# A change to a kernel

A Trainium2 kernel in raw Bass. Each change is traced through the code before it is run; then its result is given, and at the end why.

## The inputs

From the reference program:

~~~python
D_MODEL = 1024
BATCH = 1
SEQ = 1024
DEPTH = 1
CHUNK = 64
Q_BLOCK = 128
SB_HEADS = 8
SB_HEAD_DIM = 64
SB_WIDTH = SB_HEADS * SB_HEAD_DIM
HG_HEADS = 4
HG_HEAD_DIM = 128
HG_WIDTH = HG_HEADS * HG_HEAD_DIM
N_BRANCHES = 2
IN_COLS = 3 * SB_WIDTH + 4 * HG_WIDTH + N_BRANCHES * D_MODEL
N_EXPERTS = 64
TOP_K = 8
N_GROUPS = 8
TOPK_GROUPS = 4
EXPERT_DIM = 256
SHARED_DIM = 256
ROUTED_SCALE = 2.5
DISPATCH_BLOCK = 256
N_MOD = 6
EPS = 1e-6
kernel_name = 'chunk_causal_sb_hgrn2_moe_block'
_drawn_inputs = setup_inputs
def setup_inputs(seed: int = 0) -> dict:
    key = jax.random.key(seed)
    ks = jax.random.split(key, 22)
    f32 = jnp.float32
    L, D = DEPTH, D_MODEL
    def nrm(k, shape, scale):
        return jax.random.normal(k, shape, f32) * scale
    return {
        'x': nrm(ks[0], (BATCH, SEQ, D), 1.0),
        'c': nrm(ks[1], (BATCH, D), 1.0),
        'w_ada': nrm(ks[2], (L, D, N_MOD * D), 0.5 * D ** -0.5),
        'b_ada': nrm(ks[3], (L, N_MOD * D), 0.02),
        'norm1_g': 1.0 + nrm(ks[4], (L, D), 0.02),
        'w_in': nrm(ks[5], (L, D, IN_COLS), D ** -0.5),
        'sb_q_norm_g': 1.0 + nrm(ks[6], (L, SB_HEAD_DIM), 0.02),
        'sb_k_norm_g': 1.0 + nrm(ks[7], (L, SB_HEAD_DIM), 0.02),
        'hg_lb_logits': nrm(ks[8], (DEPTH + 1, HG_WIDTH), 0.1),
        'hg_norm_g': 1.0 + nrm(ks[9], (L, HG_HEAD_DIM), 0.02),
        'w_branch_sb': nrm(ks[10], (L, SB_WIDTH, D), SB_WIDTH ** -0.5),
        'w_branch_hg': nrm(ks[11], (L, HG_WIDTH, D), HG_WIDTH ** -0.5),
        'w_out': nrm(ks[12], (L, D, D), D ** -0.5),
        'norm2_g': 1.0 + nrm(ks[13], (L, D), 0.02),
        'w_router': nrm(ks[14], (L, D, N_EXPERTS), D ** -0.5),
        'router_bias': nrm(ks[15], (L, N_EXPERTS), 0.01),
        'w_e_gate': nrm(ks[16], (L, N_EXPERTS, D, EXPERT_DIM), D ** -0.5),
        'w_e_up': nrm(ks[17], (L, N_EXPERTS, D, EXPERT_DIM), D ** -0.5),
        'w_e_down': nrm(ks[18], (L, N_EXPERTS, EXPERT_DIM, D), EXPERT_DIM ** -0.5),
        'w_s_gate': nrm(ks[19], (L, D, SHARED_DIM), D ** -0.5),
        'w_s_up': nrm(ks[20], (L, D, SHARED_DIM), D ** -0.5),
        'w_s_down': nrm(ks[21], (L, SHARED_DIM, D), SHARED_DIM ** -0.5),
    }
def setup_inputs(seed=0):
    import zlib
    import numpy as np
    out = dict(_drawn_inputs(seed))
    spreads = {}
    factors = {'norm1_g': 4.263,
     'sb_q_norm_g': 23.255,
     'sb_k_norm_g': 25.587,
     'hg_lb_logits': 7.787,
     'hg_norm_g': 6.083,
     'norm2_g': 7.397,
     'router_bias': 5.227}
    for name, (base, spread) in spreads.items():
        noise = np.random.default_rng([zlib.crc32(name.encode()), seed]).standard_normal(out[name].shape)
        drawn = base * np.exp(spread * noise) if base else spread * noise
        out[name] = __import__('jax').numpy.asarray(drawn.astype(out[name].dtype))
    for name, factor in factors.items():
        out[name] = (out[name] * factor).astype(out[name].dtype)
    return out
~~~

## The kernel

This version passes the check below. Parts that the changes do not touch are left out, as marked.

~~~python
from contextlib import ExitStack
import concourse.bass as bass
import concourse.mybir as mybir
F32 = mybir.dt.float32
F32R = mybir.dt.float32r
BF16 = mybir.dt.bfloat16
I32 = mybir.dt.int32
U32 = mybir.dt.uint32
ALU = mybir.AluOpType
ACT = mybir.ActivationFunctionType
AX = mybir.AxisListType.X
P = 128
BANK = 512
EPS = 1e-6
RING = 6
LAG_S, LAG_O = 3, 3
BIG = 3.0e38
def build_program(nc, x, c, w_ada, b_ada, norm1_g, w_in, sb_q_norm_g, sb_k_norm_g, hg_lb_logits,
                  hg_norm_g, w_branch_sb, w_branch_hg, w_out, norm2_g, w_router, router_bias,
                  w_e_gate, w_e_up, w_e_down, w_s_gate, w_s_up, w_s_down, out):
    T, D = x.shape[1], x.shape[2]
    KD = D // P
    TT = T // P
    SBW, HGW = w_branch_sb.shape[1], w_branch_hg.shape[1]
    DH = sb_q_norm_g.shape[1]
    HEADS_HG = HGW // P
    PAIRS = SBW // P
    CH = 64
    NCH = T // CH
    NE, _, FE = w_e_gate.shape[1:]
    TOPK, NG = 8, 8
    GE = NE // NG
    TOPG = 4
    SCALE_R = 2.5
    NTILES = (T * TOPK + NE * (P - 1)) // P
    SLOT_TILES = P
    assert NTILES < SLOT_TILES and D == 1024 and T == 1024
    col = {"sq": 0, "sk": SBW, "v": 2 * SBW, "f": 3 * SBW, "i": 3 * SBW + HGW,
           "q": 3 * SBW + 2 * HGW, "g": 3 * SBW + 3 * HGW, "gs": 3 * SBW + 4 * HGW,
           "gh": 3 * SBW + 4 * HGW + D}
    ctx = ExitStack()
    with ctx:
        def sb(name, shape, dt=F32):
            return ctx.enter_context(nc.sbuf_tensor(name, shape, dt))
        def sem(name):
            return ctx.enter_context(nc.semaphore(name))
        def over(name, off, size, dt=F32R):
            with ExitStack() as freed:
                if off:
                    freed.enter_context(nc.sbuf_tensor(f"{name}_pad", [P, off], F32))
                return freed.enter_context(nc.sbuf_tensor(name, [P, size], dt))
        A_HT, A_O, A_QK, A_VI, A_HG, A_W = 0, 8192, 16384, 24576, 32768, 45056
        gu_parts = [over(f"gate_up_parts{b}", A, 8192) for b, A in enumerate((A_HG, A_O))]
        xg_hi_mem, xg_lo_mem = over("rows_high", A_HT + 2048, 2048), over("rows_low", A_W, 2048)
        gu_raw = [over(f"gate_up{b}", A_QK + 6144 * b, 4096, F32) for b in range(2)]
        arena = sb("arena", [P, 49152])
        def part(off, *shape, of=arena):
            n = 1
            for s in shape:
                n *= s
            flat = of[:, off:off + n]
            if len(shape) == 1:
                return flat
            names = "abcd"[:len(shape)]
            kw = {names[i]: shape[i] for i in range(1, len(shape))}
            return flat.rearrange(f"p ({' '.join(names)}) -> p {' '.join(names)}", **kw)
        hT = part(A_HT, KD, T)
        xt = part(A_O, TT, D)
        ada_w = [part(A_HG + 4096 * q, KD, BANK) if q < 3 else part(A_VI, KD, BANK) for q in range(4)]
        qT, kT = part(A_QK, PAIRS, T), part(A_QK + 4096, PAIRS, T)
        tok_w = {"i": part(A_QK, KD, BANK), "v": part(A_QK + 4096, KD, BANK)}
        tok_out = {"v": part(A_VI, TT, BANK), "i": part(A_VI + 4096, TT, BANK)}
        vtok, itok = tok_out["v"], tok_out["i"]
        chunk_w = [part(A_W + 1024 * r, KD, P) for r in range(4)]
        hgb = [{nm: part(A_HG + 6144 * b + 1024 * i, T) for i, nm in
                enumerate(("qs", "ks", "qg", "kl", "ktok", "sg"))} for b in range(2)]
        o_sb, o_hg = part(A_O, PAIRS, T), part(A_O + 4096, HEADS_HG, T)
        states = part(A_O, NCH, P)
        sc_hg = part(A_O + 2048, BANK)
        o_raw = part(A_O + 2560, T)
        a_e = [part(A_HG + 512 * r, BANK) for r in range(2)]
        a_nlk = [part(A_HG + 1024 + 512 * r, BANK) for r in range(4)]
        a_lb = [part(A_HG + 3072 + 512 * r, BANK) for r in range(4)]
        a_p = [part(A_HG + 5120 + 512 * r, BANK) for r in range(4)]
        a2_sum = [part(A_HG + 7168 + BANK * r, BANK) for r in range(2)]
        mod = part(A_HG + 8192, 4, D)
        gate1b, shift2b, scale2b, gate2b = (mod[:, i, :] for i in range(4))
        a2_w = part(A_W, KD, BANK)
        mg_w = [{"gs": part(A, KD, P), "gh": part(A + 1024, KD, P),
                 "bs": part(A + 2048, 4, P), "bh": part(A + 2560, 4, P)} for A in (A_W, A_HG)]
        mg_t = [[part(A_HG + 6144 + 1024 * r + 512 * i, BANK) for i in range(2)] for r in range(2)]
        mT = part(A_QK, KD, T)
        wo = part(A_VI, KD, D)
        x2 = part(A_HT, TT, D)
        g2b = part(A_W + 3072, D)
        h2row = [part(A_W + 1024 + 1024 * r, D) for r in range(2)]
        out_t = [part(A_W + 3072 + 512 * r, BANK) for r in range(2)]
        h2T = part(A_O, KD, T)
        ws_gu = part(A_HG, KD, 2 * FE)
        ws_d = part(A_HG + 4096, 2, D)
        a_sh = part(A_HG + 6144, 2, T)
        eqb = part(A_VI + 4096, TT, TOPK, NE)
        r_ = [part(A_W + 512 * i, TT, NE) for i in range(8)]
        r_sco, r_cho, r_cm, r_mask, r_gate, r_m8, r_sl, r_x = r_
        r_pm = part(A_VI + 4096, TT + 1, NE)
        e_gu = [part(0, KD, 2 * FE, of=gu_raw[b]) for b in range(2)]
        e_d = [part(A_QK + 6144 * b + 4096, 2, D) for b in range(2)]
        xg = [part(A_HT + 1024 * b, D) for b in range(2)]
        xg_hi = [part(1024 * b, KD, P, of=xg_hi_mem) for b in range(2)]
        xg_lo = [part(1024 * b, KD, P, of=xg_lo_mem) for b in range(2)]
        gu_hi = [part(0, KD, 2 * FE, of=g) for g in gu_parts]
        gu_lo = [part(4096, KD, 2 * FE, of=g) for g in gu_parts]
        e_s = [part(A_HT + 4096 + 256 * b, FE) for b in range(2)]
        e_a = [part(A_HT + 4608 + 256 * b, FE) for b in range(2)]
        e_aT = [part(A_HT + 5120 + 256 * b, 2, P) for b in range(2)]
        e_y = [part(A_HT + 6144 + 1024 * b, D) for b in range(2)]
        shb = part(A_VI + 4096, 2, BANK)
        ident, later, before, ones, blk = (sb(n, [P, P]) for n in ("ident", "later", "before", "ones", "blk"))
        causal = sb("causal", [P, CH])
        scanm = sb("scanm", [P, NCH, CH], BF16)
        tmp = sb("tmp", [P, 2 * T])
        T1, T2 = tmp[:, 0:T], tmp[:, T:2 * T]
        sqx = sb("sqx", [P, BANK])
        sq_t = [part(A_O + 3584, BANK), sqx[:, :]]
# ... lines 125 to 139 left out
        wr = T2[:, BANK:BANK + KD * NE].rearrange("p (k n) -> p k n", k=KD)
        tab = tmp[:, 0:2 * P].rearrange("p (i c) -> p i c", c=2)
        tabi = tmp[:, 256:256 + P].bitcast(I32)
        eid_i = tmp[:, 384:384 + P].bitcast(I32)
        need_i = tmp[:, 512:512 + P].bitcast(I32)
        gat_idx = [tmp[:, 640 + b:641 + b].bitcast(I32) for b in range(2)]
        sca_idx = [tmp[:, 642 + b:643 + b].bitcast(I32) for b in range(2)]
# ... lines 147 to 150 left out
        ps = [ctx.enter_context(nc.psum_tensor(f"ps{b}", [P, BANK], F32)) for b in range(8)]
        h2_d = nc.dram_tensor("h2_rows", (T, D), F32, kind="Internal").ap()
        tab_d = nc.dram_tensor("slot_table", (P * SLOT_TILES, 2), F32, kind="Internal").ap()
# ... lines 154 to 182 left out
        mask_ready, eid_ready = sem("mask_ready"), sem("eid_ready")
        eidtab_ready = sem("eidtab_ready")
        pay_ready, pad_out, scat_out, tab_in = sem("pay_ready"), sem("pad_out"), sem("scat_out"), sem("tab_in")
        tabi_ready = sem("tabi_ready")
        acc_half, acc_out, zero_ready = sem("acc_half"), sem("acc_out"), sem("zero_ready")
        ew_in = [[sem(f"ew_in{b}_{i}") for i in range(3)] for b in range(2)]
        staged = sem("indices_staged")
        pool_turn, sp_turn = sem("pool_turn"), sem("sp_turn")
        xg_zero = sem("xg_zeroed")
        xg_in = [sem(f"xg_in{b}") for b in range(2)]
        xt_ps, xt_hi, xt_lo = sem("xT_in_psum"), sem("xT_high_parts"), sem("xT_low_parts")
        w_hi, w_lo = sem("gate_up_high_parts"), sem("gate_up_low_parts")
        gu_ps, silu_sb, act_sb = sem("gate_up_in_psum"), sem("silu_done"), sem("act_done")
        at_ps, at_sb = sem("aT_in_psum"), sem("aT_in_sbuf")
        y_ps, y_sb = sem("y_in_psum"), sem("y_in_sbuf")
        y_out = [sem(f"y_out{b}") for b in range(2)]
        jobs, where = [], {}
        def job(*j):
            where[j] = len(jobs)
            jobs.append(j)
        job("ada")
        for half in range(2):
            for k in range(KD):
# ... lines 206 to 209 left out
        def proj(kind, cc, half):
            if half == 0:
                chunks.append((kind, cc))
            job("pj", kind, cc, half)
            if kind in ("sq", "sk"):
                pend.append(("qn", kind, cc, half))
                if len(pend) > 1:
                    job(*pend.pop(0))
        spare = [("pt", "v", t) for t in range(TT)] + [(kind, cc, half) for kind in ("sq", "sk")
                                                       for cc in range(PAIRS) for half in range(2)]
        def fill(count):
            for _ in range(count):
                if spare:
                    f = spare.pop(0)
                    if f[0] == "pt":
                        job(*f)
                    else:
                        proj(*f)
# ... lines 228 to 258 left out
        NS = len(steps)
# ... lines 260 to 296 left out
        def emptier(j):
            k = j[0]
            if k == "tr1":
                return "A" if j[1] % 2 else "V"
            if k == "pt":
                return "A" if j[2] % 2 else "V"
            if k == "mg":
                return "A" if j[1] in ("gs", "gh") else "V"
            if k == "o":
                return ""
            return "A" if k in ("pj", "oh", "tr2", "rt", "sg") else "V"
# ... lines 308 to 320 left out
        def bank(n):
            return ps[slot_of[n] % RING]
        def wait_emptied(eng, n):
            if emptier(jobs[n]) == "A":
                eng.wait_ge(act_evac, a_count[n + 1])
            else:
                eng.wait_ge(dve_evac, v_count[n + 1])
        def wait_filled(eng, *j):
            eng.wait_ge(filled, where[j] + 1)
        def bc(ap, shape):
            return ap.to_broadcast(shape)
# ... lines 332 to 335 left out
        def _(sp):
            def small(dst, src):
                sp.dma_start(dst, src).then_inc(small_in, 16)
# ... lines 339 to 372 left out
            def load_merge(dc):
                w = mg_w[dc % 2]
                for kind in ("gs", "gh"):
                    c0 = col[kind] + P * dc
                    sp.dma_start(w[kind], w_in_v[:, :, c0:c0 + P]).then_inc(mg_in[dc % 2], 16)
                for kind, src in (("bs", w_branch_sb), ("bh", w_branch_hg)):
                    sp.dma_start(w[kind], src[0].rearrange("(k p) n -> p k n", p=P)[:, :, P * dc:P * dc + P]
                                 ).then_inc(mg_in[dc % 2], 16)
# ... lines 381 to 404 left out
            sp.dma_start(out[T:T + P, :], zrow).then_inc(acc_out, 16)
            sp.wait_ge(eidtab_ready, 1)
            e_view = {0: w_e_gate[0].rearrange("e (p k) n -> p e k n", k=KD),
                      1: w_e_up[0].rearrange("e (p k) n -> p e k n", k=KD),
                      2: w_e_down[0].rearrange("e (p k) n -> p e k n", k=2)}
            def expert_of(i):
                return (sp.value_load(eid_i[0:1, bass.ds(i, 1)], min_val=0, max_val=NE - 1),
                        sp.value_load(need_i[0:1, bass.ds(i, 1)], min_val=0, max_val=1))
            def load(part_no, dst, e, need, b):
                src = e_view[part_no][:, bass.ds(e, 1), :, :].rearrange("p e k n -> p (e k) n")
                sp.dma_start(dst, src, cond=(need > 0)).then_inc(ew_in[b][part_no], 16)
            def load_gate_up(i, b, split=None):
                e, need = expert_of(i)
                if split is not None:
                    sp.wait_ge(w_lo, split)
                    sp.sem_inc(sp_turn, 1)
                load(0, e_gu[b][:, :, 0:FE], e, need, b)
                load(1, e_gu[b][:, :, FE:2 * FE], e, need, b)
            def load_down(i, b, read=None):
                e, need = expert_of(i)
                if read is not None:
                    sp.wait_ge(y_ps, read)
                    sp.sem_inc(sp_turn, 1)
                load(2, e_d[b], e, need, b)
            for b in range(2):
                load_gate_up(b, b)
                load_down(b, b)
            for t in range(TT):
                sp.wait_ge(acc_half, 2 * t + 2)
                sp.dma_start(out[P * t:P * t + P, :], x2[:, t, :]).then_inc(acc_out, 16)
            for b in range(2):
                load_gate_up(2 + b, b, 4 * (b + 1))
            with sp.Fori(0, NTILES // 2 - 1) as pair:
                i = 2 * pair
                for b in range(2):
                    load_gate_up(i + (b + 4), b, 4 * i + (4 * b + 12))
                    load_down(i + (b + 2), b, 2 * i + (2 * b + 2))
            load_down(NTILES - 1, 0, 2 * NTILES - 4)
            for b in range(2):
                for part_no in range(3):
                    tiles = (NTILES + 1) // 2 - (part_no == 2 and b)
                    sp.wait_ge(ew_in[b][part_no], 16 * tiles)
                sp.wait_ge(y_out[b], 16 * ((NTILES + 1 - b) // 2))
        @block.tensor
        def _(pe):
            def mm(o, l, r, start, stop, skip=False):
                return pe.matmul(o, l, r, start=start, stop=stop, skip_group_check=skip)
            pe.wait_ge(const_ready, 1)
            for n, j in enumerate(jobs):
                kind = j[0]
                if slot_of[n] >= RING:
                    wait_emptied(pe, ring_jobs[slot_of[n] - RING])
                pb = bank(n)
                if kind == "ada":
                    pe.wait_ge(ada_slice, 4 * KD)
                    for m in range(2):
                        for k in range(KD):
                            last = mm(pb[:, KD * m + k:KD * m + k + 1], tmp[:, D * m + k:D * (m + 1):KD],
                                      ones[:, 0:1], True, True)
                elif kind == "tr1":
# ... lines 465 to 608 left out
                elif kind == "cnt":
                    last = mm(pb[:, 0:NE], ones[:, :], r_pm[:, TT, :], True, True)
                elif kind == "eid":
                    pe.wait_ge(eid_ready, 1)
                    last = mm(pb[0:1, 0:P], eidc[:, :], ident[:, :], True, True)
                elif kind == "sd":
                    _, t, half = j
                    wait_emptied(pe, where["su", 1, 1])
                    for f in range(2):
                        last = mm(pb[:, :], a_sh[:, f, P * t:P * t + P], ws_d[:, f, BANK * half:BANK * half + BANK],
                                  f == 0, f == 1)
                last.then_inc(filled, 1)
            def turn_rows(i, b, first=False):
                pe.wait_ge(xg_in[b], (i - b) * 8 + 16)
                if not first:
                    pe.wait_ge(xt_lo, 2 * i)
                for kh in range(2):
                    for q in range(4):
                        last = pe.transpose(ps[kh][:, P * q:P * q + P], xg[b][:, 4 * kh + q:D:KD], ident[:, :])
                    last.then_inc(xt_ps, 1)
            def gate_up(i, b):
                pe.wait_ge(xt_lo, 2 * i + 2)
                pe.wait_ge(w_lo, 4 * i + 4)
                for k in range(KD):
                    o = ps[2 + b][:, :]
                    mm(o, xg_hi[b][:, k, :], gu_hi[b][:, k, :], k == 0, False)
                    mm(o, xg_hi[b][:, k, :], gu_lo[b][:, k, :], False, False)
                    last = mm(o, xg_lo[b][:, k, :], gu_hi[b][:, k, :], False, k == KD - 1)
                last.then_inc(gu_ps, 1)
            def turn_act(i, b):
                pe.wait_ge(act_sb, i + 1)
                for k in range(2):
                    last = pe.transpose(ps[4][:, P * k:P * k + P], e_a[b][:, k:FE:2], ident[:, :])
                last.then_inc(at_ps, 1)
            def down(i, b, y_before):
                pe.wait_ge(at_sb, i + 1)
                pe.wait_ge(ew_in[b][2], (i - b) * 8 + 16)
                for half in range(2):
                    if y_before is not None:
                        pe.wait_ge(y_sb, y_before + (half + 1))
                    for k in range(2):
                        last = mm(ps[5 + half][:, :], e_aT[b][:, k, :], e_d[b][:, k, BANK * half:BANK * half + BANK],
                                  k == 0, k == 1)
                    last.then_inc(y_ps, 1)
            wait_emptied(pe, len(jobs) - 1)
            turn_rows(0, 0, True)
            gate_up(0, 0)
            turn_rows(1, 1)
            gate_up(1, 1)
            turn_act(0, 0)
            turn_rows(2, 0)
            down(0, 0, None)
            gate_up(2, 0)
            turn_act(1, 1)
            turn_rows(3, 1)
            down(1, 1, 0)
            with pe.Fori(1, NTILES // 2) as pair:
                i = 2 * pair
                for b in range(2):
                    gate_up(i + (b + 1), 1 - b)
                    turn_act(i + b, b)
                    turn_rows(i + (b + 2), b)
                    down(i + b, b, 2 * i + (2 * b - 2))
            turn_act(NTILES - 1, 0)
            down(NTILES - 1, 0, 2 * NTILES - 4)
        @block.scalar
        def _(act):
            chain = [0]
            def step(ins):
                chain[0] += 1
                ins.then_inc(act_chain, 1)
                act.wait_ge(act_chain, chain[0])
            tables = [None]
            def A(out_, in_, func, **kw):
                if func in (ACT.Ln, ACT.Exp):
                    if tables[0] != "ln_exp":
                        act.preload_act_table_set("natural_log_exp_and_others")
                    tables[0] = "ln_exp"
                elif func not in (ACT.Square, ACT.Identity, ACT.Abs):
                    tables[0] = func
                return act.activation(out_, in_, func, **kw)
            def rsqrt_guess(r, v, add):
                step(A(r, v, ACT.Ln, bias=add))
                return A(r, r, ACT.Exp, scale=-0.5)
            def row_rsqrt(t):
                rsqrt_guess(rsq[:, t:t + 1], ss[:, t:t + 1], eps_c[:, 0:1]).then_inc(row_guess, 1)
# ... lines 695 to 705 left out
            def hg_step(ins):
                hs[0] += 1
                ins.then_inc(hg_a, 1)
            for n, j in enumerate(jobs):
# ... lines 710 to 720 left out
                elif kind == "pt" and mine:
                    act.copy(tok_out[j[1]][:, j[2], :], pb[:, :]).then_inc(act_evac, 1)
                elif kind == "pj":
                    _, which, cc, half = j
# ... lines 725 to 746 left out
                    else:
# ... lines 748 to 753 left out
                        step(A(sq_t[half], pb[:, :], ACT.Square))
                        act.copy(dst[:, cc, sl], pb[:, :]).then_inc(act_evac, 1)
                elif kind in ("qn", "on"):
                    act.wait_ge(filled, n + 1)
# ... lines 758 to 762 left out
                elif kind == "oh":
# ... lines 764 to 766 left out
                    if h >= 1 and half == 0:
                        act.wait_ge(hg_done, h)
                    act.copy(o_raw[:, sl], pb[:, :]).then_inc(act_evac, 1)
                elif kind == "z":
                    m = j[1]
# ... lines 772 to 790 left out
                elif kind == "o" and j[1] in turn_last:
                    act.wait_ge(filled, n + 1)
                    turn = turn_last.index(j[1])
                    act.copy(o_sb[:, turn // 2, BANK * (turn % 2):BANK * (turn % 2) + BANK],
                             ps[6 + turn % 2][:, :]).then_inc(o_evac, 1)
                elif kind == "mg" and mine:
                    _, which, dc, half = j
# ... lines 798 to 808 left out
                elif kind == "tr2":
                    _, t, kh = j
                    act.copy(h2T[:, 4 * kh:4 * kh + 4, P * t:P * t + P],
                             pb[:, :].rearrange("p (k t) -> p k t", k=4)).then_inc(act_evac, 1)
                elif kind == "rt":
                    A(r_sco[:, j[1], :], pb[:, 0:NE], ACT.Exp, scale=-1.0).then_inc(act_evac, 1)
                elif kind == "sg":
                    _, f, half = j
                    A(a_sh[:, f, BANK * half:BANK * half + BANK], pb[:, :], ACT.Silu).then_inc(act_evac, 1)
            def silu(i, b, reuse):
                act.wait_ge(gu_ps, i + 1)
                if reuse:
                    act.wait_ge(act_sb, i - 1)
                A(e_s[b], ps[2 + b][:, 0:FE], ACT.Silu).then_inc(silu_sb, 1)
            def move_xT(i, b, reuse):
                if reuse:
                    act.wait_ge(gu_ps, i - 1)
                for kh in range(2):
                    act.wait_ge(xt_ps, 2 * i + (kh + 1))
                    act.copy(xg_hi[b][:, 4 * kh:4 * kh + 4, :],
                             ps[kh][:, :].rearrange("p (k t) -> p k t", k=4)).then_inc(xt_hi, 1)
            def weights_hi(i, b, reuse):
                if reuse:
                    act.wait_ge(gu_ps, i - 1)
                for part_no in range(2):
                    act.wait_ge(ew_in[b][part_no], (i - b) * 8 + 16)
                for q in range(4):
                    act.copy(gu_hi[b][:, 2 * q:2 * q + 2, :], e_gu[b][:, 2 * q:2 * q + 2, :]).then_inc(w_hi, 1)
            act.wait_ge(acc_out, 16 * (TT + 1))
            weights_hi(0, 0, False)
            move_xT(0, 0, False)
            weights_hi(1, 1, False)
            silu(0, 0, False)
            move_xT(1, 1, False)
            weights_hi(2, 0, True)
            silu(1, 1, False)
            move_xT(2, 0, True)
            weights_hi(3, 1, True)
            silu(2, 0, True)
            move_xT(3, 1, True)
            with act.Fori(1, NTILES // 2) as pair:
                i = 2 * pair
                for b in range(2):
                    weights_hi(i + (b + 2), b, True)
                    silu(i + (b + 1), 1 - b, True)
                    move_xT(i + (b + 2), b, True)
        @block.vector
        def _(dve):
            chain = [0]
            def step(ins):
                chain[0] += 1
                ins.then_inc(dve_chain, 1)
                dve.wait_ge(dve_chain, chain[0])
            def refine(r, v, add, t):
                step(dve.scalar_tensor_tensor(t, v, add, r, ALU.add, ALU.mult))
                step(dve.tensor_tensor(t, t, r, ALU.mult))
                step(dve.tensor_scalar(t, t, -0.5, 1.5, ALU.mult, ALU.add))
                return dve.tensor_tensor(r, r, t, ALU.mult)
            dve.wait_ge(const_ready, 1)
            dve.wait_ge(small_in, 16 * 10)
            mx, e0, e1, a1 = (lbx[:, i, :] for i in range(4))
            step(dve.tensor_tensor(mx, lbl[:, 0, :], lbl[:, 1, :], ALU.max))
            step(dve.tensor_tensor(e0, lbl[:, 0, :], mx, ALU.subtract))
            dve.tensor_tensor(e1, lbl[:, 1, :], mx, ALU.subtract).then_inc(lb_diff, 1)
            dve.wait_ge(lb_exp, 1)
            step(dve.tensor_tensor(e1, e0, e1, ALU.add))
# ... lines 875 to 877 left out
            step(dve.tensor_tensor(e0, e0, a1, ALU.add))
            step(dve.tensor_scalar(gk[:, :], gk[:, :], float(DH) ** 0.5, None, ALU.mult))
            step(dve.tensor_scalar(gn[:, :], gn[:, :], float(P) ** 0.5, None, ALU.mult))
            half_p, odd_p = pos_i[:, 0:1], pos_i[:, 1:2]
            step(dve.tensor_copy(half_p, piota[:, :]))
# ... lines 883 to 893 left out
            for q in range(4):
                for k in range(KD):
# ... lines 896 to 898 left out
                    if k == 0:
                        dve.tensor_scalar(u, w, cs, None, ALU.mult).then_inc(ada_slice, 1)
                    else:
                        dve.wait_ge(ada_slice, KD * q + k)
# ... lines 903 to 930 left out
            def decay_of(h):
                return decay2[:, h % 2, :]
            def fan(instructions):
                for ins in instructions:
                    chain[0] += 1
                    ins.then_inc(dve_chain, 1)
                dve.wait_ge(dve_chain, chain[0])
            V = dve.tensor_tensor
            four = lambda ap: ap.rearrange("p t (i j) -> p t i j", j=NG)
            def second_norm(t):
                rs, row = rsq[:, TT + t:TT + t + 1], h2row[t % 2]
                dve.wait_ge(row_guess, TT + t + 1)
                step(refine(rs, ss[:, TT + t:TT + t + 1], D * EPS, rst[:, :]))
                if t >= 2:
                    wait_filled(dve, "tr2", t - 2, 1)
                    dve.wait_ge(h2_out[t % 2], 16 * (t // 2))
                step(dve.scalar_tensor_tensor(row, x2[:, t, :], rs, scale2b, ALU.mult, ALU.mult))
                V(row, row, shift2b, ALU.add).then_inc(h2_ready, 1)
# ... lines 949 to 990 left out
            def slots(n, pb):
                ni, nf, tend, base = rsm[:, 5, :].bitcast(I32), rsm[:, 6, :], rsm[:, 7, :], rsm[:, 8, :]
                dve.tensor_scalar(ni, pb[:, 0:NE], float(P - 1), None, ALU.add).then_inc(dve_evac, 1)
                wait_emptied(dve, n)
                step(dve.tensor_scalar(ni, ni, 7, None, ALU.arith_shift_right))
# ... lines 996 to 1023 left out
            def expert_table(n, pb):
                dve.tensor_scalar(eid_i[0:1, :], pb[0:1, 0:P], float(NE - 1), None, ALU.min).then_inc(dve_evac, 1)
                wait_emptied(dve, n)
                step(dve.memset(need_i[0:1, 0:2], 1))
                V(need_i[0:1, 2:P], eid_i[0:1, 2:P], eid_i[0:1, 0:P - 2], ALU.not_equal).then_inc(eidtab_ready, 1)
            for n, j in enumerate(jobs):
                kind = j[0]
# ... lines 1031 to 1103 left out
                elif kind == "z":
# ... lines 1105 to 1117 left out
                    ins.then_inc(nlk_ready, 1)
                    dve.scalar_tensor_tensor(lb, pb[:, c0:BANK], 0.0, e, ALU.min, ALU.subtract).then_inc(dve_evac, 1)
                elif kind == "s":
                    m = j[1]
                    c0 = steps[m][5]
                    lb = a_lb[m % 4][:, c0:BANK]
                    wait_emptied(dve, where["z", m])
                    dve.tensor_tensor(lb, lb, pb[:, c0:BANK], ALU.subtract).then_inc(dve_evac, 1)
                    b, k = m // A2_STEPS, m % A2_STEPS
                    if k < KD:
                        acc, w, cs = a2_sum[b % 2], a2_w[:, k, :], sc_col[:, k:k + 1]
                        if k == 0:
                            dve.wait_ge(silu_c, 1)
                            dve.wait_ge(a2_in, 16 * (b + 1))
                            dve.tensor_scalar(acc, w, cs, None, ALU.mult).then_inc(a2_slice, 1)
                        else:
                            dve.wait_ge(a2_slice, KD * b + k)
# ... lines 1135 to 1183 left out
                    wait_emptied(dve, n)
                    dve.tensor_tensor(xs, xs, t_, ALU.add).then_inc(acc_half, 1)
            dve.wait_ge(tab_in, 16)
            dve.tensor_copy(tabi, tab[:, :, 0]).then_inc(tabi_ready, 1)
            def product(i, b, reuse):
                dve.wait_ge(silu_sb, i + 1)
                if reuse:
                    dve.wait_ge(at_ps, i - 1)
                dve.tensor_tensor(e_a[b], e_s[b], ps[2 + b][:, FE:2 * FE], ALU.mult).then_inc(act_sb, 1)
            def move_aT(i, b, reuse):
                dve.wait_ge(at_ps, i + 1)
                if reuse:
                    dve.wait_ge(y_ps, 2 * i - 2)
                dve.tensor_copy(e_aT[b], ps[4][:, 0:2 * P].rearrange("p (k t) -> p k t", k=2)).then_inc(at_sb, 1)
            def scale_y(i, b, gate, reuse):
                if reuse:
                    dve.wait_ge(y_out[b], (i - b) * 8)
                for half in range(2):
                    dve.wait_ge(y_ps, 2 * i + (half + 1))
                    sl = slice(BANK * half, BANK * half + BANK)
                    dve.scalar_tensor_tensor(e_y[b][:, sl], ps[5 + half][:, :], gate, gate2b[:, sl],
                                             ALU.mult, ALU.mult).then_inc(y_sb, 1)
            def rows_lo(i, b):
                for kh in range(2):
                    dve.wait_ge(xt_hi, 2 * i + (kh + 1))
                    dve.tensor_tensor(xg_lo[b][:, 4 * kh:4 * kh + 4, :],
                                      ps[kh][:, :].rearrange("p (k t) -> p k t", k=4),
                                      xg_hi[b][:, 4 * kh:4 * kh + 4, :].bitcast(F32), ALU.subtract
                                      ).then_inc(xt_lo, 1)
            def weights_lo(i, b):
                for q in range(4):
                    dve.wait_ge(w_hi, 4 * i + (q + 1))
                    ks = slice(2 * q, 2 * q + 2)
                    dve.tensor_tensor(gu_lo[b][:, ks, :], e_gu[b][:, ks, :], gu_hi[b][:, ks, :].bitcast(F32),
                                      ALU.subtract).then_inc(w_lo, 1)
            dve.wait_ge(acc_out, 16 * (TT + 1))
            weights_lo(0, 0)
            rows_lo(0, 0)
            weights_lo(1, 1)
            product(0, 0, False)
            rows_lo(1, 1)
            weights_lo(2, 0)
            move_aT(0, 0, False)
            product(1, 1, False)
            rows_lo(2, 0)
            scale_y(0, 0, tab[:, 0, 1:2], False)
            weights_lo(3, 1)
            move_aT(1, 1, False)
            product(2, 0, True)
            rows_lo(3, 1)
            scale_y(1, 1, tab[:, 1, 1:2], False)
            with dve.Fori(1, NTILES // 2) as pair:
                i = 2 * pair
                for b in range(2):
                    weights_lo(i + (b + 2), b)
                    move_aT(i + b, b, True)
                    product(i + (b + 1), 1 - b, True)
                    rows_lo(i + (b + 2), b)
                    scale_y(i + b, b, tab[:, bass.ds(i + b, 1), 1], True)
            move_aT(NTILES - 1, 0, True)
            scale_y(NTILES - 1, 0, tab[:, NTILES - 1, 1:2], True)
        @block.gpsimd
        def _(pool):
            chain = [0]
            def step(ins):
                chain[0] += 1
                ins.then_inc(pool_chain, 1)
                pool.wait_ge(pool_chain, chain[0])
            def select(ap, pattern, cm, op, fill):
                step(pool.affine_select(out=ap, in_=ap, pattern=pattern, compare_op=op, fill=fill, base=0,
                                        channel_multiplier=cm))
# ... lines 1255 to 1263 left out
            for h in range(2):
                r = slice(CH * h, CH * h + CH)
                step(pool.memset(blk[r, r], 1.0))
                select(causal[r, :], [[1, CH]], -1, ALU.is_ge, 0.0)
# ... lines 1268 to 1326 left out
            for s in range(TT * TOPK):
                if s % TOPK == 0:
                    pool.wait_ge(pay_ready, s // TOPK + 1)
                pool.indirect_dma_start(out=tab_d, out_offset=bass.IndirectOffsetOnAxis(ap=rowi[:, s:s + 1], axis=0),
                                        in_=pay[:, s, :], in_offset=None).then_inc(scat_out, 16)
            pool.wait_ge(scat_out, 16 * TT * TOPK)
            pool.dma_start(tab, tab_d.rearrange("(p i) c -> p i c", p=P)).then_inc(tab_in, 16)
            pool.wait_ge(tabi_ready, 1)
            pool.wait_ge(acc_out, 16 * (TT + 1))
# ... lines 1336 to 1341 left out
            def gather(i, b, col_ap, count):
                pool.tensor_copy(gat_idx[b], col_ap).then_inc(staged, 1)
                pool.wait_ge(staged, count)
                pool.sem_inc(pool_turn, 1)
                pool.indirect_dma_start(out=xg[b], out_offset=None, in_=h2_d,
                                        in_offset=bass.IndirectOffsetOnAxis(ap=gat_idx[b].bitcast(U32), axis=0),
                                        bounds_check=T - 1, oob_is_err=False).then_inc(xg_in[b], 16)
            def scatter(i, b, col_ap, count, reuse):
                if reuse:
                    pool.wait_ge(y_out[b], (i - b) * 8)
                pool.tensor_copy(sca_idx[b], col_ap).then_inc(staged, 1)
                pool.wait_ge(staged, count)
                pool.wait_ge(y_sb, 2 * i + 2)
                if reuse or b:
                    pool.wait_ge(y_out[1 - b], i * 8 + 8 * b)
                pool.sem_inc(pool_turn, 1)
                pool.indirect_dma_start(out=out, out_offset=bass.IndirectOffsetOnAxis(ap=sca_idx[b].bitcast(U32), axis=0),
                                        in_=e_y[b], in_offset=None, compute_op=ALU.add).then_inc(y_out[b], 16)
            for i in range(4):
                if i >= 2:
# ... lines 1362 to 1375 left out
_INS = ["x", "c", "w_ada", "b_ada", "norm1_g", "w_in", "sb_q_norm_g", "sb_k_norm_g", "hg_lb_logits", "hg_norm_g",
        "w_branch_sb", "w_branch_hg", "w_out", "norm2_g", "w_router", "router_bias", "w_e_gate", "w_e_up",
        "w_e_down", "w_s_gate", "w_s_up", "w_s_down"]
def kernel(**inputs):
# ... lines 1380 to 1385 left out
    for name in _INS:
        a = _np.ascontiguousarray(inputs[name])
        arrays[f"in_{name}"] = a
        args.append(nc.dram_tensor(f"in_{name}", a.shape, _mybir.dt.from_np(a.dtype), kind="ExternalInput").ap())
    _, t, d = inputs["x"].shape
    args.append(nc.dram_tensor("out_rows", (t + 128, d), _mybir.dt.float32, kind="ExternalOutput").ap())
# ... lines 1392 to 1395 left out
~~~

## The check

Each version is built for the chip and then run in the instruction-level simulator with its race detector on. The run must end, and the outputs must be finite and agree with the reference within bounds. A version can fail by a data race, a semaphore race, a deadlock, NaN or inf, wrong values, a read of memory that it has not written, or a refusal by the build. The simulator fills memory that was never written with NaN and refuses most reads of bytes that still belong to an earlier tile.

## Change 1, to the kernel above

~~~diff
--- before.py
+++ after.py
@@ -51,8 +51,11 @@
                 return freed.enter_context(nc.sbuf_tensor(name, [P, size], dt))
         A_HT, A_O, A_QK, A_VI, A_HG, A_W = 0, 8192, 16384, 24576, 32768, 45056
         gu_parts = [over(f"gate_up_parts{b}", A, 8192) for b, A in enumerate((A_HG, A_O))]
-        xg_hi_mem, xg_lo_mem = over("rows_high", A_HT + 2048, 2048), over("rows_low", A_W, 2048)
+        xg_hi_mem, xg_lo_mem = over("rows_high", A_HT + 2048, 2048), over("rows_low", A_HG + 8192, 2048)
         gu_raw = [over(f"gate_up{b}", A_QK + 6144 * b, 4096, F32) for b in range(2)]
+        d_parts = [over(f"down_parts{b}", A, 4096) for b, A in enumerate((A_VI + 4096, A_W))]
+        d_raw = [over(f"down{b}", A_QK + 6144 * b + 4096, 2048, F32) for b in range(2)]
+        act_parts = over("act_parts", A_HT + 5120, 1024)
         arena = sb("arena", [P, 49152])
         def part(off, *shape, of=arena):
             n = 1
@@ -104,15 +107,18 @@
         r_sco, r_cho, r_cm, r_mask, r_gate, r_m8, r_sl, r_x = r_
         r_pm = part(A_VI + 4096, TT + 1, NE)
         e_gu = [part(0, KD, 2 * FE, of=gu_raw[b]) for b in range(2)]
-        e_d = [part(A_QK + 6144 * b + 4096, 2, D) for b in range(2)]
+        e_d = [part(0, 2, D, of=d_raw[b]) for b in range(2)]
         xg = [part(A_HT + 1024 * b, D) for b in range(2)]
         xg_hi = [part(1024 * b, KD, P, of=xg_hi_mem) for b in range(2)]
         xg_lo = [part(1024 * b, KD, P, of=xg_lo_mem) for b in range(2)]
         gu_hi = [part(0, KD, 2 * FE, of=g) for g in gu_parts]
         gu_lo = [part(4096, KD, 2 * FE, of=g) for g in gu_parts]
+        d_hi = [part(0, 2, D, of=g) for g in d_parts]
+        d_lo = [part(2048, 2, D, of=g) for g in d_parts]
         e_s = [part(A_HT + 4096 + 256 * b, FE) for b in range(2)]
         e_a = [part(A_HT + 4608 + 256 * b, FE) for b in range(2)]
-        e_aT = [part(A_HT + 5120 + 256 * b, 2, P) for b in range(2)]
+        aT_hi = [part(256 * b, 2, P, of=act_parts) for b in range(2)]
+        aT_lo = [part(512 + 256 * b, 2, P, of=act_parts) for b in range(2)]
         e_y = [part(A_HT + 6144 + 1024 * b, D) for b in range(2)]
         shb = part(A_VI + 4096, 2, BANK)
         ident, later, before, ones, blk = (sb(n, [P, P]) for n in ("ident", "later", "before", "ones", "blk"))
@@ -193,7 +199,8 @@
         xt_ps, xt_hi, xt_lo = sem("xT_in_psum"), sem("xT_high_parts"), sem("xT_low_parts")
         w_hi, w_lo = sem("gate_up_high_parts"), sem("gate_up_low_parts")
         gu_ps, silu_sb, act_sb = sem("gate_up_in_psum"), sem("silu_done"), sem("act_done")
-        at_ps, at_sb = sem("aT_in_psum"), sem("aT_in_sbuf")
+        at_ps, at_hi, at_lo = sem("aT_in_psum"), sem("aT_high_parts"), sem("aT_low_parts")
+        wd_hi, wd_lo = sem("down_high_parts"), sem("down_low_parts")
         y_ps, y_sb = sem("y_in_psum"), sem("y_in_sbuf")
         y_out = [sem(f"y_out{b}") for b in range(2)]
         jobs, where = [], {}
@@ -420,10 +427,10 @@
                     sp.sem_inc(sp_turn, 1)
                 load(0, e_gu[b][:, :, 0:FE], e, need, b)
                 load(1, e_gu[b][:, :, FE:2 * FE], e, need, b)
-            def load_down(i, b, read=None):
+            def load_down(i, b, split=None):
                 e, need = expert_of(i)
-                if read is not None:
-                    sp.wait_ge(y_ps, read)
+                if split is not None:
+                    sp.wait_ge(wd_lo, split)
                     sp.sem_inc(sp_turn, 1)
                 load(2, e_d[b], e, need, b)
             for b in range(2):
@@ -438,8 +445,8 @@
                 i = 2 * pair
                 for b in range(2):
                     load_gate_up(i + (b + 4), b, 4 * i + (4 * b + 12))
-                    load_down(i + (b + 2), b, 2 * i + (2 * b + 2))
-            load_down(NTILES - 1, 0, 2 * NTILES - 4)
+                    load_down(i + (b + 2), b, i + (b + 1))
+            load_down(NTILES - 1, 0, NTILES - 2)
             for b in range(2):
                 for part_no in range(3):
                     tiles = (NTILES + 1) // 2 - (part_no == 2 and b)
@@ -635,27 +642,31 @@
                     mm(o, xg_hi[b][:, k, :], gu_lo[b][:, k, :], False, False)
                     last = mm(o, xg_lo[b][:, k, :], gu_hi[b][:, k, :], False, k == KD - 1)
                 last.then_inc(gu_ps, 1)
-            def turn_act(i, b):
+            def turn_act(i, b, first=False):
                 pe.wait_ge(act_sb, i + 1)
+                if not first:
+                    pe.wait_ge(at_lo, i)
                 for k in range(2):
                     last = pe.transpose(ps[4][:, P * k:P * k + P], e_a[b][:, k:FE:2], ident[:, :])
                 last.then_inc(at_ps, 1)
             def down(i, b, y_before):
-                pe.wait_ge(at_sb, i + 1)
-                pe.wait_ge(ew_in[b][2], (i - b) * 8 + 16)
+                pe.wait_ge(at_lo, i + 1)
+                pe.wait_ge(wd_lo, i + 1)
                 for half in range(2):
                     if y_before is not None:
                         pe.wait_ge(y_sb, y_before + (half + 1))
+                    o, ns = ps[5 + half][:, :], slice(BANK * half, BANK * half + BANK)
                     for k in range(2):
-                        last = mm(ps[5 + half][:, :], e_aT[b][:, k, :], e_d[b][:, k, BANK * half:BANK * half + BANK],
-                                  k == 0, k == 1)
+                        mm(o, aT_hi[b][:, k, :], d_hi[b][:, k, ns], k == 0, False)
+                        mm(o, aT_hi[b][:, k, :], d_lo[b][:, k, ns], False, False)
+                        last = mm(o, aT_lo[b][:, k, :], d_hi[b][:, k, ns], False, k == 1)
                     last.then_inc(y_ps, 1)
             wait_emptied(pe, len(jobs) - 1)
             turn_rows(0, 0, True)
             gate_up(0, 0)
             turn_rows(1, 1)
             gate_up(1, 1)
-            turn_act(0, 0)
+            turn_act(0, 0, True)
             turn_rows(2, 0)
             down(0, 0, None)
             gate_up(2, 0)
@@ -827,31 +838,63 @@
                     act.wait_ge(xt_ps, 2 * i + (kh + 1))
                     act.copy(xg_hi[b][:, 4 * kh:4 * kh + 4, :],
                              ps[kh][:, :].rearrange("p (k t) -> p k t", k=4)).then_inc(xt_hi, 1)
-            def weights_hi(i, b, reuse):
+            def move_aT(i, b, reuse):
                 if reuse:
-                    act.wait_ge(gu_ps, i - 1)
+                    act.wait_ge(y_ps, 2 * i - 2)
+                act.wait_ge(at_ps, i + 1)
+                act.copy(aT_hi[b], ps[4][:, 0:2 * P].rearrange("p (k t) -> p k t", k=2)).then_inc(at_hi, 1)
+            def is_new(i):
+                return act.value_load(need_i[0:1, bass.ds(i, 1)], min_val=0, max_val=1)
+            def split_gate_up(i, b):
                 for part_no in range(2):
                     act.wait_ge(ew_in[b][part_no], (i - b) * 8 + 16)
                 for q in range(4):
                     act.copy(gu_hi[b][:, 2 * q:2 * q + 2, :], e_gu[b][:, 2 * q:2 * q + 2, :]).then_inc(w_hi, 1)
+            def weights_hi(i, b):
+                new = is_new(i)
+                with act.If(new > 0):
+                    act.wait_ge(gu_ps, i - 1)
+                    split_gate_up(i, b)
+                with act.If(new < 1):
+                    act.wait_ge(w_hi, 4 * i)
+                    act.sem_inc(w_hi, 4)
+            def split_down(i, b):
+                act.wait_ge(ew_in[b][2], (i - b) * 8 + 16)
+                act.copy(d_hi[b], e_d[b]).then_inc(wd_hi, 1)
+            def down_hi(i, b):
+                new = is_new(i)
+                with act.If(new > 0):
+                    act.wait_ge(y_ps, 2 * i - 2)
+                    split_down(i, b)
+                with act.If(new < 1):
+                    act.wait_ge(wd_hi, i)
+                    act.sem_inc(wd_hi, 1)
+            act.wait_ge(eidtab_ready, 1)
             act.wait_ge(acc_out, 16 * (TT + 1))
-            weights_hi(0, 0, False)
+            split_gate_up(0, 0)
             move_xT(0, 0, False)
-            weights_hi(1, 1, False)
+            split_gate_up(1, 1)
+            split_down(0, 0)
             silu(0, 0, False)
             move_xT(1, 1, False)
-            weights_hi(2, 0, True)
-            silu(1, 1, False)
-            move_xT(2, 0, True)
-            weights_hi(3, 1, True)
-            silu(2, 0, True)
-            move_xT(3, 1, True)
+            for i in range(2):
+                weights_hi(i + 2, i)
+                if i == 0:
+                    split_down(1, 1)
+                else:
+                    down_hi(2, 0)
+                move_aT(i, i, False)
+                silu(i + 1, 1 - i, i == 1)
+                move_xT(i + 2, i, True)
             with act.Fori(1, NTILES // 2) as pair:
                 i = 2 * pair
                 for b in range(2):
-                    weights_hi(i + (b + 2), b, True)
+                    weights_hi(i + (b + 2), b)
+                    down_hi(i + (b + 1), 1 - b)
+                    move_aT(i + b, b, True)
                     silu(i + (b + 1), 1 - b, True)
                     move_xT(i + (b + 2), b, True)
+            move_aT(NTILES - 1, 0, True)
         @block.vector
         def _(dve):
             chain = [0]
@@ -1190,11 +1233,10 @@
                 if reuse:
                     dve.wait_ge(at_ps, i - 1)
                 dve.tensor_tensor(e_a[b], e_s[b], ps[2 + b][:, FE:2 * FE], ALU.mult).then_inc(act_sb, 1)
-            def move_aT(i, b, reuse):
-                dve.wait_ge(at_ps, i + 1)
-                if reuse:
-                    dve.wait_ge(y_ps, 2 * i - 2)
-                dve.tensor_copy(e_aT[b], ps[4][:, 0:2 * P].rearrange("p (k t) -> p k t", k=2)).then_inc(at_sb, 1)
+            def act_lo(i, b):
+                dve.wait_ge(at_hi, i + 1)
+                dve.tensor_tensor(aT_lo[b], ps[4][:, 0:2 * P].rearrange("p (k t) -> p k t", k=2),
+                                  aT_hi[b].bitcast(F32), ALU.subtract).then_inc(at_lo, 1)
             def scale_y(i, b, gate, reuse):
                 if reuse:
                     dve.wait_ge(y_out[b], (i - b) * 8)
@@ -1210,37 +1252,60 @@
                                       ps[kh][:, :].rearrange("p (k t) -> p k t", k=4),
                                       xg_hi[b][:, 4 * kh:4 * kh + 4, :].bitcast(F32), ALU.subtract
                                       ).then_inc(xt_lo, 1)
-            def weights_lo(i, b):
+            def is_new(i):
+                return dve.value_load(need_i[0:1, bass.ds(i, 1)], min_val=0, max_val=1)
+            def split_gate_up(i, b):
                 for q in range(4):
                     dve.wait_ge(w_hi, 4 * i + (q + 1))
                     ks = slice(2 * q, 2 * q + 2)
                     dve.tensor_tensor(gu_lo[b][:, ks, :], e_gu[b][:, ks, :], gu_hi[b][:, ks, :].bitcast(F32),
                                       ALU.subtract).then_inc(w_lo, 1)
+            def weights_lo(i, b):
+                new = is_new(i)
+                with dve.If(new > 0):
+                    split_gate_up(i, b)
+                with dve.If(new < 1):
+                    dve.wait_ge(w_hi, 4 * i + 4)
+                    dve.wait_ge(w_lo, 4 * i)
+                    dve.sem_inc(w_lo, 4)
+            def split_down(i, b):
+                dve.wait_ge(wd_hi, i + 1)
+                dve.tensor_tensor(d_lo[b], e_d[b], d_hi[b].bitcast(F32), ALU.subtract).then_inc(wd_lo, 1)
+            def down_lo(i, b):
+                new = is_new(i)
+                with dve.If(new > 0):
+                    split_down(i, b)
+                with dve.If(new < 1):
+                    dve.wait_ge(wd_hi, i + 1)
+                    dve.wait_ge(wd_lo, i)
+                    dve.sem_inc(wd_lo, 1)
             dve.wait_ge(acc_out, 16 * (TT + 1))
-            weights_lo(0, 0)
+            split_gate_up(0, 0)
             rows_lo(0, 0)
-            weights_lo(1, 1)
+            split_gate_up(1, 1)
+            split_down(0, 0)
             product(0, 0, False)
             rows_lo(1, 1)
-            weights_lo(2, 0)
-            move_aT(0, 0, False)
-            product(1, 1, False)
-            rows_lo(2, 0)
-            scale_y(0, 0, tab[:, 0, 1:2], False)
-            weights_lo(3, 1)
-            move_aT(1, 1, False)
-            product(2, 0, True)
-            rows_lo(3, 1)
-            scale_y(1, 1, tab[:, 1, 1:2], False)
+            for i in range(2):
+                weights_lo(i + 2, i)
+                if i == 0:
+                    split_down(1, 1)
+                else:
+                    down_lo(2, 0)
+                act_lo(i, i)
+                product(i + 1, 1 - i, i == 1)
+                rows_lo(i + 2, i)
+                scale_y(i, i, tab[:, i, 1:2], False)
             with dve.Fori(1, NTILES // 2) as pair:
                 i = 2 * pair
                 for b in range(2):
                     weights_lo(i + (b + 2), b)
-                    move_aT(i + b, b, True)
+                    down_lo(i + (b + 1), 1 - b)
+                    act_lo(i + b, b)
                     product(i + (b + 1), 1 - b, True)
                     rows_lo(i + (b + 2), b)
                     scale_y(i + b, b, tab[:, bass.ds(i + b, 1), 1], True)
-            move_aT(NTILES - 1, 0, True)
+            act_lo(NTILES - 1, 0)
             scale_y(NTILES - 1, 0, tab[:, NTILES - 1, 1:2], True)
         @block.gpsimd
         def _(pool):
~~~

### Trace

**Step 1. Hunks in order.**
- Buffers: `xg_lo_mem` moves from A_W to A_HG+8192. New overlays are `d_parts` (A_VI+4096 and A_W, 4096 each), `d_raw` (the old `e_d` places) and `act_parts` (A_HT+5120, 1024).
- Views: `e_d` is re-based, `d_hi/d_lo` and `aT_hi/aT_lo` are new, `e_aT` is gone.
- Semaphores: `at_sb` becomes `at_hi`, `at_lo`; `wd_hi`, `wd_lo` are new.
- SP: `load_down` waits on `wd_lo` instead of `y_ps`.
- PE: `turn_act` waits on `at_lo`; `down` uses three float32r products on banks 5 and 6.
- ACT: gains `move_aT`, `split_down` and conditional splits on `need_i`.
- DVE: gains `act_lo` and the conditional low halves; it loses `move_aT`.

**Step 2. Do the new bytes collide?** In arena elements:
- `act_parts` is 5120..6144. `e_a` ends at 4608+512=5120 and `e_y` begins at 6144.
- `xg_hi` is 2048..4096 and `e_s` 4096..4608.
- `gu_parts` are 32768..40960 and 8192..16384.
- `xg_lo` is 40960..43008, over `gate1b` and `shift2b`. `gate2b`, still read by `scale_y`, is 44032..45056.
- `gu_raw` is 16384..20480 and 22528..26624; `d_raw` is 20480..22528 and 26624..28672.
- `d_parts` is 28672..32768 and 45056..49152, ending exactly with the arena.

No two live expert buffers overlap. The overlays lie inside the arena, so SBUF does not grow.

**Step 3. Are the earlier users of those bytes finished?** The old owners are `shb`, `r_pm`, `eqb`, `r_`, `h2row`, `x2`, `gate1b` and `shift2b`. ACT and DVE start with `wait_ge(acc_out, 16 * (TT + 1))`. That count needs every x2 DMA, each after `acc_half`, which DVE raises at the end of the shared-expert additions. `x2` is therefore read out.

Could Pool's slot-table scatter still read something in A_W? The placement of `pay` is left out. ACT's first write to `d_parts` follows `move_xT(0, 0, False)`, which waits on `xt_ps`. That needs `turn_rows(0)`, then `xg_in[0]`, and Pool issues that gather only after `scat_out` and `tabi_ready`. The order holds wherever `pay` lives. `xg_lo` is written after `xt_hi`, later still.

**Step 4. Who writes `need_i` before ACT and DVE load it?** DVE writes it and raises `eidtab_ready`. ACT waits on `eidtab_ready` itself. DVE has no such wait, and program order alone would not cover a sequencer's load. However, SP passes `wait_ge(eidtab_ready, 1)` before issuing the x2 DMAs, and DVE waits for all nine `acc_out` increments. That orders it through SP.

**Step 5. Index ranges.** NTILES = (8192+8128)//128 = 127. The loops run pair 1..62, i = 2..124. `weights_hi` reaches 127, inside the 128-entry table. SP's loop, pairs 0..61, loads gate/up up to 122+5 = 127, so `ew_in[1]` gets 64 times 16 = 1024, and tile 127 waits for (127-1)*8+16 = 1024. Down loads reach 125 in the loop, then 126. `down_hi` reaches 124+2 = 126 with buffer 1-b = 0. `wd_lo` for the last load is NTILES-2 = 125, raised by tile 124, the last user of raw buffer 0. These agree.

**Step 6. Gate/up reuse when the expert is new.** For tile 2, ACT waits `gu_ps` >= 1, so `gate_up(0)` has read the parts. DVE writes `gu_lo` after `w_hi`, hence after that wait too. SP loads tile 4 after `w_lo` >= 12, when tile 2's split is complete on both engines.

**Step 7. The skip path.** Does skipping leave the right weights? `need_i[i]` is zero only where tile i-2, in the same buffer, has the same expert, so `gu_hi/lo` and `d_hi/lo` still hold it. The first two tiles are split unconditionally.

Can `sem_inc` overtake earlier engine increments? ACT does `wait_ge(w_hi, 4 * i)` first and DVE does `wait_ge(w_lo, 4 * i)`, so all earlier increments have landed; later ones are issued afterwards. The down pair has `wd_hi` >= i and `wd_lo` >= i. Thresholds therefore keep a single meaning, and PE's wait inherits the earlier split's completion.

**Step 8. Skipped loads and `ew_in`.** A skipped tile's DMA increment is now awaited by nobody at once. The count is taken to rise even where `cond` is false, since SP's final waits expect 16 per tile. ACT's wait for a new tile j is the total of all loads through j, and load j+2 is not issued until tile j is split. A full total means every piece has landed, which is what the Trainium skill's page on DMA bandwidth and descriptors demands; no partial value is waited for.

**Step 9. Activation path.** ACT copies bank 4 after `at_ps`, DVE subtracts after `at_hi`, and PE's next transpose waits `at_lo` >= i. Two engines never meet in bank 4. `aT_hi[b]` is rewritten only after `y_ps` >= 2i-2, when tile i-2's `down` has finished; `aT_lo` follows through `at_hi`. `down` waits `at_lo` and `wd_lo`, both i+1. VectorE takes one PSUM input here, which the PSUM page allows.

**Step 10. Down weights.** A new `down_hi(i)` waits `y_ps` >= 2i-2, then the load. Raw buffer reuse: tile i's load waits `wd_lo` >= i-1, the split of tile i-2. PE no longer reads raw `e_d`, so dropping SP's `y_ps` wait loses nothing.

**Step 11. Deadlock, first trips.**
- ACT at `down_hi(2, 0)` needs `y_ps` >= 2. PE's `down(0)` needs `at_lo` 1 and `wd_lo` 1. `move_aT(0)` and `split_down(0)` precede on ACT, and `act_lo(0)` precedes on DVE.
- `load_down(2)` stands behind SP's gate/up load 4, needing `w_lo` 12, which tile 2 raises earlier.
- Pair 1: `weights_hi(4)` needs `gu_ps` 3; `gate_up(2)` needs `xt_lo` 6 and `w_lo` 12, both from the preceding trip. `down_hi(3)` needs `y_ps` 4; `down(1)` needs `at_lo` 2, `wd_lo` 2 and `y_sb` 2, from the preceding trip.

**Step 12. Deadlock, middle and end.** For trip n, `move_aT(n)` needs `turn_act(n)`, which follows `down(n-1)` and `gate_up(n+1)` on PE. Their inputs (`at_lo` n, `wd_lo` n, `w_lo` 4n+8, `xt_lo` 2n+4) come from trip n-1. `down_hi(n+1)` needs SP past gate/up load n+3, whose `w_lo` 4n+8 is tile n+1's. The final `move_aT(126)` meets `turn_act(126)`, and `act_lo(126)` feeds `down(126)`. No cycle appears.

**Step 13. Numbers and legality.** `aT_hi*d_hi + aT_hi*d_lo + aT_lo*d_hi` drops only low times low. `start` is set at k == 0 on the first product alone, `stop` on the last; output is 512 fp32, one bank. Operands are float32r tiles written by ACT and DVE under that dtype, as in the gate/up split. The k interleaving of `k:FE:2` matches `(p k)`.

**Step 14. Weighing.** No fault was found. The riskiest new point is the bulk increment on a skipped tile, which could meet a wait for an earlier tile's split before that split has landed; `dve.wait_ge(w_lo, 4 * i)` before `dve.sem_inc(w_lo, 4)` closes it. Residual doubt lies in how conditional blocks and unawaited skipped loads are judged by the checker. The forecast is a pass.

Verdict before the run: it passes the check (chance of passing: 82 in 100).

### Result

The version passed the check.

## Why change 1 passed

A near version failed with a semaphore race:

~~~text
SemaphoreRace: Activation (I-5614) increments semaphore 195:gate_up_high_parts from 8 to 12 and is not ordered after DVE (I-8368)'s wait for it >= 5, which can be met by Activation (I-5580) (incremented it to 5) and also by this update: on hardware the wait may pass after either.
~~~

From that version to this one:

~~~diff
--- before.py
+++ after.py
@@ -857,4 +857,5 @@
                     split_gate_up(i, b)
                 with act.If(new < 1):
+                    act.wait_ge(w_hi, 4 * i)
                     act.sem_inc(w_hi, 4)
             def split_down(i, b):
@@ -867,4 +868,5 @@
                     split_down(i, b)
                 with act.If(new < 1):
+                    act.wait_ge(wd_hi, i)
                     act.sem_inc(wd_hi, 1)
             act.wait_ge(eidtab_ready, 1)
@@ -1265,4 +1267,5 @@
                 with dve.If(new < 1):
                     dve.wait_ge(w_hi, 4 * i + 4)
+                    dve.wait_ge(w_lo, 4 * i)
                     dve.sem_inc(w_lo, 4)
             def split_down(i, b):
@@ -1275,4 +1278,5 @@
                 with dve.If(new < 1):
                     dve.wait_ge(wd_hi, i + 1)
+                    dve.wait_ge(wd_lo, i)
                     dve.sem_inc(wd_lo, 1)
             dve.wait_ge(acc_out, 16 * (TT + 1))
~~~

The easiest place to break is the skip path of `weights_hi`. `act.sem_inc(w_hi, 4)` belongs to the sequencer, while the preceding `w_hi` increments ride on ACT copies. The PSUM page states the rule: a sequencer instruction waits only for earlier instructions to be dispatched, not completed.

The message fits tile 2 being skipped. `split_gate_up(1, 1)` moves `w_hi` from 4 to 8, and DVE's `dve.wait_ge(w_hi, 4 * i + (q + 1))` at i = 1, q = 0 waits for 5. The copy I-5580 raises it to 5, and I-5614 raises it from 8 to 12. Without a wait, those 4 units could land first on hardware, and DVE could subtract `gu_hi` before its copy finished.

Here `act.wait_ge(w_hi, 4 * i)`, which is 8 for tile 2, stands before the increment. All four copies of tile 1 have then landed, so the bulk increment can no longer meet the wait for 5 in their place. `act.wait_ge(wd_hi, i)`, `dve.wait_ge(w_lo, 4 * i)` and `dve.wait_ge(wd_lo, i)` do the same for the other counters. The message names only `gate_up_high_parts`; races on `w_lo` and `wd_hi` are likely too.

The trace in hindsight. The forecast was right. Step 7 decided it: it asked whether `sem_inc` can overtake earlier engine increments and closed that with the wait on `4 * i` in both ACT and DVE, and with i for the down counters. Step 14 ranked the DVE line first, whereas the near version's message fell on ACT's `w_hi` increment, which step 7 also covers.

One detail of step 12 is false: `wd_lo` n does not come from trip n-1, since trip n runs the down split of tile n+1, so tile n-1's split raises it in trip n-2. That is earlier still, so the absence of a cycle stands. Step 8 rested on a guess that a load with a false `cond` still raises `ew_in`; the pass settles that for the simulator only, and a chip was not run. Step 3 did not need the left-out placement of `pay`: its order holds wherever `pay` lives. The pass also settles, in the simulator, step 14's doubt about the conditional blocks.

To carry over. When a skipped block is replaced by a sequencer `sem_inc` on a counter that engine instructions also raise, check that, for each wait that does not count this `sem_inc`, it is ordered after the increments which that wait counts, as by a wait in the same path for the total of all earlier increments, or after the wait itself.
